# A change to a kernel

A Trainium2 kernel in raw Bass. Each change is traced through the code before it is run; then its result is given, and at the end why.

## The inputs

From the reference program:

~~~python
D_MODEL = 2048
BATCH = 1
SEQ = 256
DEPTH = 2
CHUNK = 64
Q_BLOCK = 128
ROPE_THETA = 10000.0
EPS = 1e-6
NEG_INF = -1e30
N_BRANCH = 4
BRANCH_WIDTH = 512
A_GROUPS = 4
A_GROUP_W = 128
A_WIDTH = A_GROUPS * A_GROUP_W
A_BLOCK = 128
B_HEADS = 4
B_Q_RANK = 512
B_KV_RANK = 256
B_NOPE = 128
B_ROPE = 64
B_V = 128
B_WIDTH = B_HEADS * B_V
C_HEADS = 4
C_HEAD_DIM = 128
C_WIDTH = C_HEADS * C_HEAD_DIM
C_IDX_HEADS = 8
C_IDX_DIM = 64
C_TOPK = 256
D_HEADS = 8
D_KV_HEADS = 2
D_HEAD_DIM = 64
D_WIDTH = D_HEADS * D_HEAD_DIM
D_WINDOW = 128
D_WINDOW_CHUNKS = D_WINDOW // CHUNK
IN_WIDTH = sum(w for _, w in IN_SPLITS)
kernel_name = "chunk_causal_hybrid_gated_parallel_mixers"
_drawn_inputs = setup_inputs
def setup_inputs(seed: int = 0) -> dict:
    key = jax.random.key(seed)
    ks = jax.random.split(key, 16)
    f32 = jnp.float32
    def nrm(k, shape, scale):
        return jax.random.normal(k, shape, f32) * scale
    return {
        "x": nrm(ks[0], (BATCH, SEQ, D_MODEL), 1.0),
        "pre_norm_g": 1.0 + nrm(ks[1], (DEPTH, D_MODEL), 0.02),
        "w_in": nrm(ks[2], (DEPTH, D_MODEL, IN_WIDTH), D_MODEL ** -0.5),
        "a_ln_g": 1.0 + nrm(ks[3], (DEPTH, A_WIDTH), 0.02),
        "a_w_s": nrm(ks[4], (DEPTH, A_GROUPS, A_BLOCK, A_BLOCK), A_BLOCK ** -0.5),
        "a_b_s": 1.0 + nrm(ks[5], (DEPTH, A_GROUPS, A_BLOCK), 0.02),
        "b_q_norm_g": 1.0 + nrm(ks[6], (DEPTH, B_Q_RANK), 0.02),
        "b_kv_norm_g": 1.0 + nrm(ks[7], (DEPTH, B_KV_RANK), 0.02),
        "b_w_uq": nrm(ks[8], (DEPTH, B_Q_RANK, B_HEADS, B_NOPE + B_ROPE), B_Q_RANK ** -0.5),
        "b_w_ukv": nrm(ks[9], (DEPTH, B_KV_RANK, B_HEADS, B_NOPE + B_V), B_KV_RANK ** -0.5),
        "c_ik_norm_g": 1.0 + nrm(ks[10], (DEPTH, C_IDX_DIM), 0.02),
        "d_sinks": nrm(ks[11], (DEPTH, D_HEADS), 0.5),
        "w_branch": nrm(ks[12], (DEPTH, N_BRANCH, BRANCH_WIDTH, D_MODEL), BRANCH_WIDTH ** -0.5),
        "w_out": nrm(ks[13], (DEPTH, D_MODEL, D_MODEL), D_MODEL ** -0.5),
        "post_norm_g": 1.0 + nrm(ks[14], (DEPTH, D_MODEL), 0.02),
    }
def setup_inputs(seed=0):
    import zlib
    import numpy as np
    out = dict(_drawn_inputs(seed))
    spreads = {}
    factors = {'a_ln_g': 3.243, 'a_b_s': 2.791, 'b_q_norm_g': 8.0, 'b_kv_norm_g': 6.114, 'd_sinks': 8.0}
    for name, (base, spread) in spreads.items():
        noise = np.random.default_rng([zlib.crc32(name.encode()), seed]).standard_normal(out[name].shape)
        drawn = base * np.exp(spread * noise) if base else spread * noise
        out[name] = __import__('jax').numpy.asarray(drawn.astype(out[name].dtype))
    for name, factor in factors.items():
        out[name] = (out[name] * factor).astype(out[name].dtype)
    return out
~~~

## The kernel

This version passes the check below. Parts that the changes do not touch are left out, as marked.

~~~python
from contextlib import ExitStack
import numpy as np
import concourse.bass as bass
from concourse import mybir
F32 = mybir.dt.float32
F32R = mybir.dt.float32r
BF16 = mybir.dt.bfloat16
I32 = mybir.dt.int32
ALU = mybir.AluOpType
ACT = mybir.ActivationFunctionType
AX_X = mybir.AxisListType.X
P = 128
DEPTH, SEQ, D_MODEL = 2, 256, 2048
TT = SEQ // P
KT = D_MODEL // P
CHUNK = 64
N_BRANCH, BW = 4, 512
# ... lines 18 to 26 left out
D_HEADS, D_KV, D_DIM = 8, 2, 64
D_FIRST = SEQ - 3 * CHUNK
EPS = 1e-6
# ... lines 30 to 39 left out
KC = 2
NW = 512
MG = 12
MW = MIX // MG
SLOTS = 4
WARM = 10
COLUMNS = DEPTH * (KT + A_GROUPS)
CPG = KT // KC
NG = D_MODEL // NW
# ... lines 49 to 56 left out
CHUNKS = OUT0 + NG * CPG
# ... lines 58 to 61 left out
DR_OUT = DR_GATE + GATES
DRAINS = DR_OUT + NG
PAIRS = 2
# ... lines 65 to 71 left out
DVE_STEPS = (["rn", "A1", "gelu", "vn", "zA", "Bn", "A2", "B1", "yA", "zB", "B3k", "ikn", "B3q", "B4max",
# ... lines 73 to 76 left out
HEADS = [f"hT{b}" for b in range(8)]
PE_ALL = [PE_STEPS, HEADS + PE_STEPS]
ACT_ALL = [HEADS[1:] + ACT_STEPS, HEADS + ACT_STEPS]
DVE_ALL = [["hT0a"] + HEADS[1:] + DVE_STEPS,
# ... lines 81 to 84 left out
        self.sem, self.layers, self.n = sem, layers, 0
        self.names = [name for names in layers for name in names]
    def did(self, name):
        assert self.names[self.n] == name, (self.names[self.n], name)
        self.n += 1
        return self.sem, 1
    def at(self, layer, name):
        return sum(len(names) for names in self.layers[:layer]) + self.layers[layer].index(name) + 1
def trunk(nc, x, x_t, w_in, a_ln_g, a_w_t, b_q_norm_g, b_kv_norm_g, b_w_uq, b_w_ukv,
          c_ik_norm_g, d_sinks, w_branch, w_out, post_norm_g, tables, masks, out):
    with ExitStack() as ctx:
        def sb(name, shape, dt=F32):
            return ctx.enter_context(nc.sbuf_tensor(name, shape, dt))
        def sem(name):
            return ctx.enter_context(nc.semaphore(name))
        wide = sb("wide", [P, TT, D_MODEL])
        area = sb("area", [P, TT, D_MODEL])
        lhs = sb("lhs", [P, 2, KT, SEQ], F32R)
        yT = sb("yT", [P, 2, 2, BKT, SEQ], F32R)
        raw = sb("raw", [P, SLOTS, KC * NW])
        w_hi = sb("w_hi", [P, SLOTS, KC * NW], F32R)
        w_lo = sb("w_lo", [P, SLOTS, KC * NW], F32R)
        proj = sb("proj", [P, TT, MIX])
        gate = sb("gate", [P, TT, NW])
        turned = sb("turned", [P, 12 * SEQ])
        tmp = sb("tmp", [P, 2, NW])
# ... lines 111 to 115 left out
        ms = sb("ms", [P, 4])
        rn = sb("rn", [P, TT])
        rn_half = sb("rn_half", [P, TT])
        rs = sb("rs", [P, 4])
        half = sb("half", [P, 4], I32)
        nt = sb("nt", [P, 4])
        mh = sb("mh", [P, 4])
        ss = sb("ss", [P, TT, NG])
        sq = sb("sq", [P, TT, NG])
# ... lines 125 to 133 left out
        ps = ctx.enter_context(nc.psum_tensor("ps", [P, 8, 512], F32))
        consts_loaded, x_stored, out_stored = sem("consts_loaded"), sem("x_stored"), sem("out_stored")
        head_ready = sem("head_ready")
        masks_loaded = sem("masks_loaded")
        out_ready = sem("out_ready")
        raw_loaded = [sem(f"raw_loaded{s}") for s in range(SLOTS)]
        hi_done, lo_done, mm_done = sem("hi_done"), sem("lo_done"), sem("mm_done")
        pool_lo = sem("pool_lo")
        act_drained, dve_drained = sem("act_drained"), sem("dve_drained")
        aw_loaded, gains_loaded, post_loaded = sem("aw_loaded"), sem("gains_loaded"), sem("post_loaded")
        res_loaded = [sem(f"res_loaded{n}") for n in range(NG)]
# ... lines 145 to 150 stand in the diff
        dve_s, pool_s = Steps(sem("dve_steps"), DVE_ALL), Steps(sem("pool_steps"), POOL_ALL)
        ident = tabs[:, 0:128]
        identb = mask[:, 0, 0:128]
        cos64 = tabs[:, 128:192].rearrange("p (t d) -> p t d", t=TT)
        sin64 = tabs[:, 192:256].rearrange("p (t d) -> p t d", t=TT)
# ... lines 156 to 159 left out
        def part(name, w, t=slice(None)):
            return proj[:, t, COL[name]:COL[name] + w]
        gelu_arg = wide[:, :, 0:2 * BW]
        lat_q = wide[:, :, 0:B_HEADS * QW]
        lat_kv = wide[:, :, 768:768 + B_HEADS * KVW]
        q_rope = wide[:, :, 1792:2048]
# ... lines 166 to 168 left out
        prob, probT = area[:, 0], area[:, 1]
        post_g = proj[:, 0, 0:D_MODEL]
# ... lines 171 to 179 left out
        def bank(b, a=0, n=512):
            return ps[:, b, a:a + n]
# ... lines 182 to 193 left out
        def wslot(buf, slot, shape):
            nk, n = shape
            return buf[:, slot].rearrange("p (k n) -> p k n", k=KC)[:, 0:nk, 0:n]
        def gcol(l, k):
            return proj[:, 0, x_at + k:x_at + k + 1] if l == 0 else gcols[:, l * KT + k:l * KT + k + 1]
        def lo_seen(eng, l, j):
            by_pool = l * len(POOL_LO) + len([i for i in POOL_LO if i <= j])
            if j in POOL_LO:
                eng.wait_ge(pool_lo, by_pool)
            else:
                eng.wait_ge(lo_done, l * CHUNKS + j + 1 - by_pool)
        def w_shape(j):
            if LATENT0 <= j < LATENT0 + LATENT // 2:
                return KC, B_HEADS * QW // 2
            if LATENT0 + LATENT // 2 <= j < LATENT0 + LATENT:
                return 1, B_HEADS * KVW // 2
            if j < GATE0:
                return KC, MW
            return KC, NW
        def load_residual(eng, src, n):
            c = slice(n * NW, (n + 1) * NW)
            eng.dma_start(area[:, :, c], src[0].rearrange("(t p) d -> p t d", p=P)[:, :, c]).then_inc(res_loaded[n], 16)
        block = ctx.enter_context(nc.Block())
        @block.sync
        def _(sp):
            def load(l, j, slot, src):
# ... lines 220 to 223 left out
                sp.dma_start(wslot(raw, slot, src.shape[1:]), src).then_inc(raw_loaded[slot], 16)
            def of(w, l, k0, nk, c0, n):
                return w[bass.ds(l, 1), k0 * P:(k0 + nk) * P, bass.ds(c0, n)].rearrange("a (k p) n -> p (a k) n", p=P)
            def load_xT(c):
                a, b = KC * c * SEQ, KC * (c + 1) * SEQ
                sp.dma_start(proj[:, 0, 1024 + a:1024 + b], x_t[:, COLUMNS + a:COLUMNS + b]).then_inc(xt_loaded[c], 16)
            def load_first(k):
                n = w_shape(0)[1]
                sp.dma_start(wslot(raw, 0, (KC, n))[:, k:k + 1], of(w_in, 0, k, 1, 0, n)).then_inc(
                    first_loaded if k == 0 else raw_loaded[0], 16)
            for l in range(DEPTH):
                def mix_groups(g0, n, j0):
                    for g in range(n):
                        for c in range(CPG):
                            if l == 0 and g0 == 0 and g == 0:
                                if c > 0:
                                    if c == 2:
                                        sp.wait_ge(first_loaded, 16)
                                    if c == 3:
                                        sp.wait_ge(raw_loaded[0], 16)
# ... lines 244 to 248 left out
                            if l == 0 and g0 == 0 and g == 1 and 1 <= c < 5:
                                w = slice((c - 1) * NW, c * NW)
                                sp.dma_start(wide[:, :, w], x[0].rearrange("(t p) d -> p t d", p=P)[:, :, w]).then_inc(x_loaded[c - 1], 16)
                            load(l, j0 + c + g * CPG, c % SLOTS, of(w_in, l, KC * c, KC, g0 * MW + g * MW, MW))
                mix_groups(0, LATENT_AT, 0)
                j = LATENT0
                for h in range(2):
                    for c in range(2):
                        n = B_HEADS * QW // 2
                        src = b_w_uq[bass.ds(l, 1), KC * c * P:KC * (c + 1) * P].rearrange(
                            "a (k p) h d -> p (a k) (h d)", p=P)[:, :, h * n:(h + 1) * n]
                        load(l, j, j % SLOTS, src)
                        j += 1
                for h in range(2):
                    for c in range(2):
# ... lines 264 to 266 left out
                        load(l, j, j % SLOTS, src)
                        j += 1
                mix_groups(LATENT_AT, MG - LATENT_AT, LATENT0 + LATENT)
                for g2 in range(GATES // 2):
                    for h in range(2):
                        for c in range(CG):
                            j = GATE0 + h * CG + c + g2 * (2 * CG)
                            if c < CPG:
                                src = of(w_in, l, KC * c, KC, g2 * (2 * NW) + (MIX + h * NW), NW)
                            else:
                                k0 = KC * (c - CPG)
                                src = w_branch[bass.ds(l, 1), bass.ds(g2 // 2, 1), k0 * P:(k0 + KC) * P,
                                               bass.ds((g2 % 2) * (2 * NW) + h * NW, NW)].rearrange(
                                    "a b (k p) n -> p (a b k) n", p=P)
                            load(l, j, (GATE0 + h * CG + c) % SLOTS, src)
                sp.wait_ge(dve_s.sem, dve_s.at(l, "yD"))
                if l > 0:
                    sp.wait_ge(x_stored, l * (NG * 16))
                for n in range(NG):
                    load_residual(sp, out if l > 0 else x, n)
# ... lines 287 to 302 stand in the diff
            def link(ins):
                links[0] += 1
                ins.then_inc(pool_link, 1)
                pool.wait_ge(pool_link, links[0])
            def rope(dst, src, cos, sin, t, heads, d, copies=1, step=None):
# ... lines 308 to 317 left out
                for i in range(copies):
                    pool.tensor_tensor(dst[i][:, :, 0], a[:, :, 0], b[:, :, 0], ALU.subtract)
                    last = pool.tensor_tensor(dst[i][:, :, 1], a[:, :, 1], b[:, :, 1], ALU.add)
# ... lines 321 to 323 left out
            pool.memset(tmp[:, 0, 8:16], 0.0).then_inc(act_drained, PAIRS)
            pool.memset(tmp[:, 0, 16:24], 0.0).then_inc(dve_drained, PAIRS)
            for l in range(DEPTH):
                def store(n):
                    c = slice(n * NW, (n + 1) * NW)
                    if n == 0:
                        pool.wait_ge(head_ready, l * 2)
                    else:
                        pool.wait_ge(dve_s.sem, dve_s.at(l, f"xn{n}"))
                    pool.sem_inc(pool_waited, 1)
                    pool.dma_start(out[0].rearrange("(t p) d -> p t d", p=P)[:, :, c], wide[:, :, c]).then_inc(x_stored, 16)
                if l == 0:
                    pool.wait_ge(mm_done, SLOTS + CPG)
                    pool.dma_start(mask_rows, masks).then_inc(masks_loaded, 16)
                    pool.dma_start(tabs[:], tables).then_inc(consts_loaded, 16)
                    pool.wait_ge(masks_loaded, 16)
# ... lines 340 to 349 stand in the diff
                    pool.wait_ge(act_s.sem, act_s.at(l, "ss"))
                    pool.wait_ge(x_stored, l * (NG * 16))
                pool.dma_start(a_wT[0:64], a_w_t[l, 0:64]).then_inc(aw_loaded, 16)
                pool.dma_start(a_wT[64:128, :, 64:128], a_w_t[l, 64:128, :, 64:128]).then_inc(aw_loaded, 16)
                for dst, src in ((g_ln, a_ln_g), (g_q, b_q_norm_g), (g_kv, b_kv_norm_g), (g_ik, c_ik_norm_g), (sink, d_sinks)):
                    pool.dma_start(dst, src[bass.ds(l, 1)].to_broadcast([P, src.shape[1]])).then_inc(gains_loaded, 16)
                pool.wait_ge(act_drained, l * DR_OUT + 4 + PAIRS)
                pool.wait_ge(dve_drained, l * DRAINS + 4 + PAIRS)
# ... lines 358 to 360 left out
                link(pool.tensor_scalar(gelu_arg, gelu_arg, GELU_C, 1.0, ALU.mult, ALU.add))
# ... lines 362 to 372 left out
                pool.wait_ge(act_drained, l * DR_OUT + LATENT_AT + 2 + PAIRS)
                pool.wait_ge(dve_drained, l * DRAINS + LATENT_AT + 2 + PAIRS)
# ... lines 375 to 382 left out
                pool.wait_ge(act_drained, l * DR_OUT + 14 + PAIRS)
                pool.wait_ge(dve_drained, l * DRAINS + 14 + PAIRS)
# ... lines 385 to 397 left out
                pool.wait_ge(act_drained, l * DR_OUT + DR_GATE + PAIRS)
                pool.wait_ge(dve_drained, l * DRAINS + DR_GATE + PAIRS)
# ... lines 400 to 409 left out
                for j in POOL_LO:
                    n, s = w_shape(j), j % SLOTS
                    pool.wait_ge(hi_done, l * CHUNKS + j + 1)
                    pool.tensor_tensor(wslot(w_lo, s, n), wslot(raw, s, n), wslot(w_hi, s, n).bitcast(F32),
                                       ALU.subtract).then_inc(pool_lo, 1)
                pool.wait_ge(dve_s.sem, dve_s.at(l, "yD"))
                pool.dma_start(post_g, post_norm_g[bass.ds(l, 1)].to_broadcast([P, D_MODEL])).then_inc(post_loaded, 16)
        @block.scalar
        def _(act):
            def split(l, j, jn=None):
                jn = j if jn is None else jn
                n, s = w_shape(jn), jn % SLOTS
                act.wait_ge(raw_loaded[s], (l * CHUNKS + (j - s)) * (16 // SLOTS) + 16)
                act.wait_ge(mm_done, l * CHUNKS + j + 1)
                act.activation(wslot(w_hi, s, n), wslot(raw, s, n), ACT.Copy).then_inc(hi_done, 1)
            def splits(l, a, b):
                for j in range(a, b):
                    split(l, j)
            def drain(l, q, dst, seen, scale=1.0):
                act.wait_ge(mm_done, l * CHUNKS + seen + 1 + SLOTS)
# ... lines 430 to 435 left out
            def softmax(t, heads, place, at, scale, first=0):
                width = P * (t + 1)
                for h in range(heads):
                    b, a = place(h, t)
                    last = act.activation(prob[:, at + h * width + first:at + (h + 1) * width],
                                          bank(b, a + first, width - first), ACT.Exp,
# ... lines 442 to 451 left out
            act.dma_start(xT[:, 1], x_t[:, COLUMNS + SEQ:COLUMNS + KC * SEQ]).then_inc(xt_loaded[0], 16)
            act.wait_ge(warm, 1)
            act.activation(ms[:, 0:1], sel[:, 0, 0:1], ACT.Copy)
            for l in range(DEPTH):
                def input_hi(b):
                    act.wait_ge(pe_s.sem, pe_s.at(l, f"hT{b}"))
                    for i in range(2):
                        k = 2 * b + i
                        last = act.activation(lhs[:, 0, k], bank(4 + b % 4, i * SEQ, SEQ), ACT.Copy, scale=gcol(l, k))
                    last.then_inc(*act_s.did(f"hT{b}"))
                def squares(part, c):
                    for t in range(TT):
                        last = act.activation(area[:, t, c], wide[:, t, c], ACT.Square, accum_out=ss[:, t, part:part + 1])
                    return last
                if l == 0:
                    n = w_shape(0)[1]
                    for k in range(KC):
                        act.wait_ge(first_loaded if k == 0 else raw_loaded[0], 16)
                        act.activation(wslot(w_hi, 0, (KC, n))[:, k], wslot(raw, 0, (KC, n))[:, k], ACT.Copy).then_inc(
                            first_hi if k == 0 else hi_done, 1)
                    act.wait_ge(first_x, 16)
                    act.activation(gcols[:], proj[:, 0, x_at:1024], ACT.Copy)
                    for c in range(1, CPG):
                        act.wait_ge(xt_loaded[c], 16)
                        for k in range(KC * c, KC * (c + 1)):
                            last = act.activation(lhs[:, 0, k], xT[:, k], ACT.Copy, scale=gcol(l, k))
# ... lines 478 to 487 stand in the diff
                    input_hi(4)
                    input_hi(5)
                    splits(l, 5, 7)
                    act.wait_ge(dve_s.sem, dve_s.at(l, "xn2"))
                    squares(0, slice(0, 3 * NW))
# ... lines 493 to 496 left out
                    squares(1, slice(3 * NW, D_MODEL)).then_inc(*act_s.did("ss"))
                for g in range(1, 5):
                    j = g * CPG
                    if l == 0 and g == 1:
                        splits(l, j, j + 1)
                        for i in range(NG):
                            splits(l, j + 1 + i, j + 2 + i)
                            act.wait_ge(x_loaded[i], 16)
                            last = squares(i, slice(i * NW, (i + 1) * NW))
# ... lines 506 to 574 left out
                for G in range(GATES):
# ... lines 576 to 581 left out
                    if G > 0:
                        splits(l, j + 1, j + 2)
                        act.wait_ge(mm_done, l * CHUNKS + (j - 3) + 1 + SLOTS)
                        if G == 1:
                            act.wait_ge(dve_s.sem, dve_s.at(l, "zD"))
                        else:
                            act.wait_ge(dve_drained, l * DRAINS + DR_GATE + G - 1 + PAIRS)
# ... lines 589 to 631 left out
                    if G in (0, 5):
                        name, buf, b0 = {0: ("yB", 1, 4), 5: ("yC", 0, 4)}[G]
                        for i in range(2):
                            turned_hi(l, name, b0 + i, yT[:, buf, 0, 2 * i:2 * i + 2].rearrange("p k s -> p (k s)"), 0.25, last=(i == 1))
# ... lines 636 to 660 left out
                    if G == GATES - 1:
                        for i in range(4):
                            turned_hi(l, "M0", 4 + i, lhs[:, 0, 2 * i:2 * i + 2].rearrange("p k s -> p (k s)"), last=(i == 3))
                j = OUT0
                act.wait_ge(mm_done, l * CHUNKS + (j - 3) + 1 + SLOTS)
                act.wait_ge(dve_drained, l * DRAINS + DR_OUT - 1 + PAIRS)
# ... lines 667 to 670 left out
                for i in range(2):
                    turned_hi(l, "M1", 4 + i, lhs[:, 0, 8 + 2 * i:10 + 2 * i].rearrange("p k s -> p (k s)"), last=(i == 1))
                splits(l, j + 2, j + 5)
                for i in range(2):
                    turned_hi(l, "M2", 6 + i, lhs[:, 0, 12 + 2 * i:14 + 2 * i].rearrange("p k s -> p (k s)"), last=(i == 1))
                splits(l, j + 5, j + 8)
                def out_squares(n):
                    act.wait_ge(mm_done, l * CHUNKS + OUT0 + (n + 1) * CPG + SLOTS)
                    b0 = (n % 2) * 2
                    act.activation(gate[:, 0], bank(b0), ACT.Square, accum_out=sq[:, 0, n:n + 1]).then_inc(*act_s.did(f"sq{n}0"))
                    act.wait_ge(dve_s.sem, dve_s.at(l, f"og{n}"))
                    act.activation(gate[:, 1], bank(b0 + 1), ACT.Square, accum_out=sq[:, 1, n:n + 1]).then_inc(*act_s.did(f"sq{n}1"))
                for n in range(1, NG):
                    j = OUT0 + n * CPG
# ... lines 685 to 690 stand in the diff
                act.activation(gate[:, 1], bank(3), ACT.Square, accum_out=sq[:, 1, 3:4]).then_inc(*act_s.did("sq31"))
                assert act_s.n == sum(len(names) for names in ACT_ALL[:l + 1])
        @block.vector
        def _(dve):
            links = [0]
            def link(ins):
                links[0] += 1
                ins.then_inc(dve_link, 1)
                dve.wait_ge(dve_link, links[0])
            def own_wait():
                dve.sem_inc(dve_waited, 1)
            def split(l, j, jn=None):
                jn = j if jn is None else jn
                if j in POOL_LO:
                    return
                n, s = w_shape(jn), jn % SLOTS
                dve.wait_ge(hi_done, l * CHUNKS + j + 1)
                dve.tensor_tensor(wslot(w_lo, s, n), wslot(raw, s, n), wslot(w_hi, s, n).bitcast(F32),
                                  ALU.subtract).then_inc(lo_done, 1)
            def splits(l, a, b):
                for j in range(a, b):
                    split(l, j)
# ... lines 713 to 720 stand in the diff
                for i in range(3):
                    for c in range(n):
                        yc = y[:, c:c + 1]
                        last = dve.scalar_tensor_tensor(out=a[:, c:c + 1], in0=yc, scalar=yc, in1=m[:, c:c + 1],
                                                        op0=ALU.mult, op1=ALU.mult)
                    link(last)
                    last = dve.scalar_tensor_tensor(out=y, in0=a, scalar=1.5, in1=y, op0=ALU.add, op1=ALU.mult)
                    if i < 2:
                        link(last)
                return last
            def mean_square(dst, v, n):
                return dve.tensor_tensor_reduce(gate[:, 0, 0:n], v, v, 1.0 / n, EPS,
                                                ALU.mult, ALU.add, dst)
            def turned_lo(l, name, b, dst, hi, scale=1.0, last=True):
                ins = dve.scalar_tensor_tensor(out=dst, in0=bank(b), scalar=scale, in1=hi.bitcast(F32),
                                               op0=ALU.mult, op1=ALU.subtract)
# ... lines 737 to 744 left out
            def times_silu(name, part_name):
                dve.wait_ge(act_s.sem, act_s.at(l, name))
                z = part(part_name, BW)
                dve.scalar_tensor_tensor(out=z, in0=gate[:], scalar=1.0, in1=z, op0=ALU.add, op1=ALU.mult).then_inc(*dve_s.did(name))
            def forbid(t, heads, place, part, first):
# ... lines 750 to 753 left out
                return dve.memset(scores[:, :, :, first:first + CHUNK], NEG)
            def row_max(l, t, heads, place, first=0):
                width = P * (t + 1)
                for b, hs in by_bank(place, heads, t):
                    last = dve.tensor_reduce(mx[:, t, hs[0]:hs[-1] + 1:hs[1] - hs[0]],
                                             bank(b, 0, len(hs) * width).rearrange("p (h s) -> p h s", h=len(hs))[:, :, first:],
                                             AX_X, ALU.max)
                return last
            def attended(name, dst, z, b0, heads, ts):
                dve.wait_ge(pe_s.sem, pe_s.at(l, name))
                for i, t in enumerate(ts):
                    r = rinv[:, t, 0:heads].unsqueeze(2).to_broadcast([P, heads, BW // heads])
                    link(dve.tensor_tensor(dst[:, t].rearrange("p (h d) -> p h d", h=heads),
                                           bank(b0 + i).rearrange("p (h d) -> p h d", h=heads), r, ALU.mult))
                    last = dve.tensor_tensor(dst[:, t], dst[:, t], z[:, t], ALU.mult)
                last.then_inc(*dve_s.did(name))
            def gate_over_sum(name, t):
                link(dve.tensor_tensor(sums[:, t], sums[:, t], ex[:, t], ALU.add))
# ... lines 772 to 774 left out
            def gated(name, t, b):
                dve.wait_ge(pe_s.sem, pe_s.at(l, name))
                dve.wait_ge(act_s.sem, act_s.at(l, f"zT{t}"))
                y = part("d_q", BW).rearrange("p i (k s) -> p i k s", k=2)[:, :, :, t * P:(t + 1) * P]
                dve.tensor_tensor(y, bank(b).rearrange("p (i k s) -> p i k s", i=2, k=2), y, ALU.mult).then_inc(*dve_s.did(name))
# ... lines 780 to 804 stand in the diff
                        k = 2 * b + i
                        last = dve.scalar_tensor_tensor(out=lhs[:, 1, k], in0=bank(4 + b % 4, i * SEQ, SEQ), scalar=gcol(l, k),
                                                        in1=lhs[:, 0, k].bitcast(F32), op0=ALU.mult, op1=ALU.subtract)
                    last.then_inc(*dve_s.did(f"hT{b}"))
                def xT_lo(k):
                    return dve.scalar_tensor_tensor(out=lhs[:, 1, k], in0=xT[:, k], scalar=gcol(l, k),
                                                    in1=lhs[:, 0, k].bitcast(F32), op0=ALU.mult, op1=ALU.subtract)
                def norm():
                    dve.wait_ge(act_s.sem, act_s.at(l, "ss"))
                    link(dve.tensor_reduce(ms[:, 0:TT], ss[:, :, 0:NG if l == 0 else 2], AX_X, ALU.add))
                    link(dve.tensor_scalar(ms[:, 0:TT], ms[:, 0:TT], 1.0 / D_MODEL, EPS, ALU.mult, ALU.add))
                    link(rsqrt(TT))
                    dve.tensor_scalar(rn_half[:], rs[:, 0:TT], 0.5, None, ALU.mult)
                    dve.tensor_copy(rn[:], rs[:, 0:TT]).then_inc(*dve_s.did("rn"))
                if l == 0:
                    n = w_shape(0)[1]
                    for k in range(KC):
                        dve.wait_ge(first_x if k == 0 else xt_loaded[0], 16)
                        link(dve.tensor_scalar(lhs[:, 0, k], xT[:, k], gcol(l, k), None, ALU.mult))
                        xT_lo(k)
                        dve.wait_ge(first_hi if k == 0 else hi_done, 1)
                        last = dve.tensor_tensor(wslot(w_lo, 0, (KC, n))[:, k], wslot(raw, 0, (KC, n))[:, k],
                                                 wslot(w_hi, 0, (KC, n))[:, k].bitcast(F32), ALU.subtract)
                        last.then_inc(*dve_s.did("hT0a") if k == 0 else (lo_done, 1))
                    for c in range(1, CPG):
                        dve.wait_ge(act_s.sem, act_s.at(l, f"hT{c}"))
                        for k in range(KC * c, KC * (c + 1)):
                            last = xT_lo(k)
                        last.then_inc(*dve_s.did(f"hT{c}"))
                        split(l, c)
                else:
# ... lines 836 to 843 stand in the diff
                    splits(l, 3, 5)
                    input_lo(4)
                    input_lo(5)
                    dve.wait_ge(dve_drained, l * DRAINS + PAIRS)
                    stream(3)
# ... lines 849 to 873 left out
                dve.scalar_tensor_tensor(out=u, in0=gelu_arg[:, :, 0:BW], scalar=1.0, in1=u, op0=ALU.add, op1=ALU.mult)
                link(dve.scalar_tensor_tensor(out=v, in0=gelu_arg[:, :, BW:2 * BW], scalar=1.0, in1=v, op0=ALU.add, op1=ALU.mult))
# ... lines 876 to 886 left out
                link(dve.tensor_scalar(ms[:, 0:2], mv[:, :, 1], 0.25, EPS, ALU.mult, ALU.add))
                link(rsqrt(2))
                link(dve.tensor_scalar(rs[:, 0:2], rs[:, 0:2], 0.5, None, ALU.mult))
                for t in range(TT):
                    last = dve.tensor_scalar(v[:, t], v[:, t], mv[:, t, 0:1], rs[:, t:t + 1], ALU.subtract, ALU.mult)
# ... lines 892 to 900 left out
                dve.wait_ge(act_drained, l * DR_OUT + 5 + PAIRS)
# ... lines 902 to 953 left out
                dve.wait_ge(act_drained, l * DR_OUT + 13 + PAIRS)
# ... lines 955 to 989 left out
                def sink_maxima(name, out_name, t):
                    dve.wait_ge(pe_s.sem, pe_s.at(l, name))
                    first = t * D_FIRST
# ... lines 993 to 1012 left out
                def select(name, t, r0, r1):
                    width = 128 * (t + 1)
                    first, dst = idx_score[:, t, 0:width], idx_work[:, t, 0:width]
# ... lines 1016 to 1024 left out
                def merge(G, ahead=lambda: None):
                    b, n = G // NG, G % NG
                    dve.wait_ge(act_drained, l * DR_OUT + DR_GATE + G + 1 + PAIRS)
                    dve.wait_ge(mm_done, l * CHUNKS + GATE0 + (G + 1) * CG + SLOTS)
                    cols = wide[:, :, n * NW:(n + 1) * NW]
# ... lines 1030 to 1036 left out
                    last.then_inc(dve_drained, 1)
                for G in range(GATES):
# ... lines 1039 to 1100 left out
                    if G == 9:
                        dve.wait_ge(act_s.sem, act_s.at(l, "yD"))
                        for i in range(2):
                            last = dve.scalar_tensor_tensor(out=both(yT[:, 1], 1, 2 * i), in0=part("d_q", BW, i), scalar=0.25,
                                                            in1=both(yT[:, 1], 0, 2 * i).bitcast(F32), op0=ALU.mult, op1=ALU.subtract)
# ... lines 1106 to 1128 left out
                    if G == GATES - 1:
                        dve.wait_ge(act_s.sem, act_s.at(l, "M0"))
                        for i in range(4):
                            turned_lo(l, "M0", 4 + i, both(lhs, 1, 2 * i), both(lhs, 0, 2 * i), last=(i == 3))
# ... lines 1133 to 1136 left out
                for i in range(2):
                    turned_lo(l, "M1", 4 + i, both(lhs, 1, 8 + 2 * i), both(lhs, 0, 8 + 2 * i), last=(i == 1))
                splits(l, j + 3, j + 5)
                dve.wait_ge(act_s.sem, act_s.at(l, "M2"))
                for i in range(2):
                    turned_lo(l, "M2", 6 + i, both(lhs, 1, 12 + 2 * i), both(lhs, 0, 12 + 2 * i), last=(i == 1))
                splits(l, j + 5, j + 8)
                def out_drain(n):
                    dve.wait_ge(mm_done, l * CHUNKS + OUT0 + (n + 1) * CPG + SLOTS)
                    dve.wait_ge(post_loaded, l * 16 + 16)
                    c, b0 = slice(n * NW, (n + 1) * NW), (n % 2) * 2
                    dve.tensor_tensor(wide[:, 1, c], bank(b0 + 1), post_g[:, c], ALU.mult).then_inc(*dve_s.did(f"og{n}"))
                    dve.wait_ge(act_s.sem, act_s.at(l, f"sq{n}0"))
                    dve.tensor_tensor(wide[:, 0, c], bank(b0), post_g[:, c], ALU.mult).then_inc(dve_drained, 1)
                for n in range(1, NG):
                    j = OUT0 + n * CPG
# ... lines 1153 to 1160 stand in the diff
                link(dve.tensor_scalar(ms[:, 0:TT], ms[:, 0:TT], 1.0 / D_MODEL, EPS, ALU.mult, ALU.add))
                dve.wait_ge(act_s.sem, act_s.at(l, "sq31"))
                link(dve.scalar_tensor_tensor(out=ms[:, 0:TT], in0=sq[:, :, NG - 1], scalar=1.0 / D_MODEL, in1=ms[:, 0:TT],
                                              op0=ALU.mult, op1=ALU.add))
                link(rsqrt(TT))
# ... lines 1166 to 1176 stand in the diff
                s = jn % SLOTS
                lo_seen(pe, l, j)
                wh, wl = wslot(w_hi, s, (nk, n)), wslot(w_lo, s, (nk, n))
                for k in range(nk):
                    for t in range(TT):
                        hi, lo = (left[:, i, k0 + k, t * P:(t + 1) * P] for i in range(2))
                        o = bank(b0 + t, 0, n)
                        a, z = first and k == 0, last and k == nk - 1
                        pe.matmul(o, hi, wh[:, k], start=a, stop=False)
                        pe.matmul(o, hi, wl[:, k], start=False, stop=False)
                        mm = pe.matmul(o, lo, wh[:, k], start=False, stop=z)
                mm.then_inc(mm_done, 1)
            def chunks(l, j0, left, n, b0, a, b, total=CPG):
                for c in range(a, b):
                    chunk(l, j0 + c, j0 + c, left, KC * c, KC, n, b0, c == 0, c == total - 1)
            def pair_free(l, q):
                pe.wait_ge(act_drained, l * DR_OUT + q + 1 + PAIRS)
                pe.wait_ge(dve_drained, l * DRAINS + q + 1 + PAIRS)
# ... lines 1195 to 1197 left out
            def turn_y(name, src, b0=4):
                for k in range(BKT):
                    for t in range(TT):
                        last = turn(b0 + k // 2, (k % 2) * SEQ + t * P, src[:, t, k * P:(k + 1) * P])
                last.then_inc(*pe_s.did(name))
            def turn_heads(b0, src, n):
                for k in range(n):
                    for t in range(TT):
                        last = turn(b0 + k // 2, (k % 2) * SEQ + t * P, src[:, t, k * P:(k + 1) * P])
# ... lines 1207 to 1209 left out
            def scores(t, heads, place, m, part, first=0):
                width = 128 * (t + 1)
                for b, hs in by_bank(place, heads, t):
                    if m is not None:
                        pe.matmul(bank(b, 0, len(hs) * width), identb, m.unsqueeze(1).to_broadcast([P, len(hs), width]),
                                  start=True, stop=True)
                return products(t, heads, place, part, m is None, first)
            def products(t, heads, place, part, fresh, first=0):
                width = 128 * (t + 1)
                begin = [hs[0] for _, hs in by_bank(place, heads, t)]
                for h in range(heads):
                    b, a = place(h, t)
                    q, k = part(h, t, slice(first, width))
                    mm = pe.matmul(bank(b, a + first, width - first), q, k, start=fresh and h in begin,
                                   stop=True, skip_group_check=True)
                return mm
# ... lines 1226 to 1235 left out
            def weigh(t, heads, b, at, d, value):
                for h in range(heads):
                    for k in range(t + 1):
                        i = h * (t + 1) + k
                        mm = pe.matmul(bank(b, h * d, d), probT[:, at + i * P:at + (i + 1) * P], value(k, h),
                                       start=(k == 0), stop=(k == t))
                return mm
            def weigh_turned(t, b):
                for i in range(BKT):
                    turn(b + 1, i * P, part("d_z", BW, t)[:, i * P:(i + 1) * P])
                for i in range(BKT):
                    for k in range(t + 1):
                        for h in (2 * i, 2 * i + 1):
                            at = (h * (t + 1) + k) * P
                            g = h // (D_HEADS // D_KV)
                            mm = pe.matmul(ps[half(h), b, i * P:(i + 1) * P], part("d_v", 128, k)[:, g * D_DIM:(g + 1) * D_DIM],
                                           probT[:, at:at + P], start=k == 0, stop=k == t)
                return mm
            def keep_clock(n):
                for i in range(n):
                    pe.matmul(bank(7), ident, tabs[:], start=True, stop=True)
# ... lines 1257 to 1259 left out
            for l in range(DEPTH):
                for c in range(CPG):
                    if l > 0 and c in (0, 1, 3, 5):
                        n = (c + 1) // 2
                        for b in (2 * n, 2 * n + 1):
                            if n == 0:
                                pe.wait_ge(head_ready, (l - 1) * 2 + b + 1)
# ... lines 1267 to 1277 left out
                    if l == 0 and c == 0:
                        for k in range(KC):
                            seen(dve_s, "hT0a") if k == 0 else lo_seen(pe, 0, 0)
                            n = w_shape(0)[1]
                            wh, wl = wslot(w_hi, 0, (KC, n))[:, k], wslot(w_lo, 0, (KC, n))[:, k]
                            for t in range(TT):
                                hi, lo = (lhs[:, i, k, t * P:(t + 1) * P] for i in range(2))
# ... lines 1285 to 1287 left out
                                mm = pe.matmul(o, lo, wh, start=False, stop=False)
                        mm.then_inc(mm_done, 1)
# ... lines 1290 to 1295 left out
                for g in range(5, 9):
                    j = g * CPG
                    b0 = 2 * (g % 2)
                    if g == 7:
# ... lines 1300 to 1302 left out
                        for t in range(TT):
                            for i in range(A_GROUPS):
                                mm = pe.matmul(bank(4 + t, i * P, P), a_wT[:, i], part("a_v", BW, t)[:, i * P:(i + 1) * P],
                                               start=True, stop=True)
                        mm.then_inc(*pe_s.did("A2"))
# ... lines 1308 to 1317 left out
                for h in range(2):
                    pair_free(l, 7 + h)
                    n = B_HEADS * QW // 2
                    b0 = 2 * ((9 + h) % 2)
# ... lines 1322 to 1324 left out
                for h in range(2):
                    pair_free(l, 9 + h)
                    n = B_HEADS * KVW // 2
                    b0 = 2 * ((11 + h) % 2)
# ... lines 1329 to 1331 left out
                for g in range(9, MG):
                    j = LATENT0 + LATENT + (g - 9) * CPG
                    q = g + LAT_GROUPS
                    b0 = 2 * (q % 2)
# ... lines 1336 to 1377 left out
                for G in range(GATES):
# ... lines 1379 to 1391 left out
                    if G == 2:
                        seen(act_s, "C2")
                        def index(t):
                            width = 128 * (t + 1)
                            for h in range(I_HEADS):
                                b, a = pair_place(h, t)
                                mm = pe.matmul(bank(b, a, width), ciqT[half(h), h // 2, t * P:(t + 1) * P],
# ... lines 1399 to 1432 left out
                    else:
                        pe.wait_ge(act_drained, l * DR_OUT + DR_GATE + G + PAIRS)
# ... lines 1435 to 1469 left out
                    chunks(l, j, lhs, NW, 0, 5, CPG)
                    if G == GATES - 1:
                        turn_heads(4, wide, 8).then_inc(*pe_s.did("M0"))
                    b = G // NG
                    if G % NG == 0:
# ... lines 1475 to 1477 left out
                    else:
                        pe.wait_ge(dve_drained, l * DRAINS + DR_GATE + G + PAIRS)
                    chunks(l, j + CPG, yT[:, b % 2], NW, 2, 0, CPB, CPB)
                seen(dve_s, "M0")
                turn_heads(4, wide[:, :, 2 * NW:3 * NW], 4).then_inc(*pe_s.did("M1"))
                for n in range(NG):
                    if n == 0:
                        pe.wait_ge(act_drained, l * DR_OUT + DR_OUT + PAIRS)
                    elif n == 1:
                        pe.wait_ge(dve_drained, l * DRAINS + DR_OUT + PAIRS)
                    else:
                        seen(act_s, f"sq{n - 2}1")
                        pe.wait_ge(dve_drained, l * DRAINS + DR_OUT + n - 1 + PAIRS)
                    j = OUT0 + n * CPG
                    b0 = 2 * (n % 2)
                    if n == 0:
                        chunks(l, j, lhs, NW, b0, 0, 3)
                        pe.wait_ge(dve_drained, l * DRAINS + DR_OUT + PAIRS)
                        turn_heads(6, wide[:, :, 3 * NW:4 * NW], 4).then_inc(*pe_s.did("M2"))
                        chunks(l, j, lhs, NW, b0, 3, 4)
                        seen(dve_s, "M1")
                        chunks(l, j, lhs, NW, b0, 4, 6)
                        seen(dve_s, "M2")
                        chunks(l, j, lhs, NW, b0, 6, CPG)
# ... lines 1502 to 1519 stand in the diff
    tab = np.zeros((P, 512), f)
    tab[:, 0:128] = np.eye(P, dtype=f)
    pos = np.arange(SEQ, dtype=f)
    for dim, at in ((64, 128), (128, 256)):
        inv = (f(1.0) / (f(10000.0) ** (np.arange(0, dim, 2, dtype=f) / f(dim)))).astype(f)
# ... lines 1525 to 1535 left out
def laid_out(inputs):
    a = {n: np.asarray(v) for n, v in inputs.items()}
    rows = a["pre_norm_g"].reshape(DEPTH * KT, P), a["a_b_s"].reshape(DEPTH * A_GROUPS, P)
# ... lines 1539 to 1541 left out
def kernel(**inputs):
# ... lines 1543 to 1551 left out
    args.append(nc.dram_tensor("out_0_dram", (1, SEQ, D_MODEL), F32, kind="ExternalOutput").ap())
# ... lines 1553 to 1555 left out
~~~

## The check

Each version is built for the chip and then run in the instruction-level simulator with its race detector on. The run must end, and the outputs must be finite and agree with the reference within bounds. A version can fail by a data race, a semaphore race, a deadlock, NaN or inf, wrong values, a read of memory that it has not written, or a refusal by the build. The simulator fills memory that was never written with NaN and refuses most reads of bytes that still belong to an earlier tile. The race detector takes semaphore waits and drains, with what follows from them, as order. Queue order serves between TensorE's matmuls and transposes, except in the row-tile case below; on another engine it does not order a compute instruction's write after an earlier compute instruction's read, whatever the distance. It also counts as data races, when nothing orders them, two engines on one PSUM bank and 32-partition quadrant, reads included; two matmuls from different row tiles of one tiling mode into one bank and quadrant; and two Pool instructions in which different Q7 cores both read or both write the same 16 partitions, the cores being counted from each operand's start partition. A wait on an engine's compute instruction covers its earlier compute instructions. Most reads of SBUF or PSUM bytes last written under another tensor's name are refused, padding included.

## Change 1, to the kernel above

~~~diff
--- before.py
+++ after.py
@@ -145,6 +145,7 @@
         xt_loaded = [sem(f"xt_loaded{c}") for c in range(CPG)]
         x_loaded = [sem(f"x_loaded{i}") for i in range(NG)]
         first_x, first_loaded, first_hi, warm = sem("first_x"), sem("first_loaded"), sem("first_hi"), sem("warm")
+        dve_last = sem("dve_last")
         dve_link, pool_link = sem("dve_link"), sem("pool_link")
         dve_waited, pool_waited = sem("dve_waited"), sem("pool_waited")
         pe_s, act_s = Steps(sem("pe_steps"), PE_ALL), Steps(sem("act_steps"), ACT_ALL)
@@ -287,16 +288,12 @@
                 for g in range(NG):
                     for c in range(CPG):
                         load(l, OUT0 + c + g * CPG, c % SLOTS, of(w_out, l, KC * c, KC, g * NW, NW))
-            for i in range(2):
-                c = slice(i * NW // 2, (i + 1) * NW // 2)
-                sp.wait_ge(head_ready, 2 * (DEPTH - 1) + i + 1)
-                sp.dma_start(out[0].rearrange("(t p) d -> p t d", p=P)[:, :, c], wide[:, :, c]).then_inc(out_stored, 16)
-            for n in range(1, NG):
-                for t in range(TT):
+            for t in range(TT):
+                for n in range(NG):
                     c = slice(n * NW, (n + 1) * NW)
-                    sp.wait_ge(out_ready, (n - 1) * TT + t + 1)
+                    sp.wait_ge(out_ready, t * NG + n + 1)
                     sp.dma_start(out[0, t * P:(t + 1) * P, c], wide[:, t, c]).then_inc(out_stored, 16)
-            sp.wait_ge(out_stored, (2 + (NG - 1) * TT) * 16)
+            sp.wait_ge(out_stored, TT * NG * 16)
         @block.gpsimd
         def _(pool):
             links = [0]
@@ -340,10 +337,6 @@
                     pool.sem_inc(pool_waited, 1)
                     pool.tensor_copy(mask[:], mask_rows).then_inc(*pool_s.did("mask"))
                 else:
-                    pool.wait_ge(hi_done, l * CHUNKS + 1)
-                    n = w_shape(0)
-                    pool.tensor_tensor(wslot(w_lo, 0, n), wslot(raw, 0, n), wslot(w_hi, 0, n).bitcast(F32),
-                                       ALU.subtract).then_inc(lo_done, 1)
                     for n in range(NG):
                         store(n)
                     pool.wait_ge(pe_s.sem, pe_s.at(l, "hT7"))
@@ -478,10 +471,9 @@
                         last.then_inc(*act_s.did(f"hT{c}"))
                         split(l, c)
                 else:
-                    splits(l, 0, 1)
                     input_hi(0)
                     input_hi(1)
-                    splits(l, 1, 3)
+                    splits(l, 2, 3)
                     input_hi(2)
                     input_hi(3)
                     splits(l, 3, 5)
@@ -685,6 +677,8 @@
                     splits(l, j, j + 4)
                     out_squares(n - 1)
                     splits(l, j + 4, j + 8)
+                if l + 1 < DEPTH:
+                    splits(l + 1, 0, 2)
                 act.wait_ge(pe_s.sem, pe_s.at(l, "out3"))
                 act.activation(gate[:, 0], bank(2), ACT.Square, accum_out=sq[:, 0, 3:4]).then_inc(*act_s.did("sq30"))
                 act.wait_ge(mm_done, (l + 1) * CHUNKS + SLOTS)
@@ -713,8 +707,9 @@
             def drain(l, q, dst, seen, scale=1.0):
                 dve.wait_ge(mm_done, l * CHUNKS + seen + 1 + SLOTS)
                 dve.tensor_scalar(dst, bank((q % 2) * 2 + 1, 0, dst.shape[-1]), scale, None, ALU.mult).then_inc(dve_drained, 1)
-            def rsqrt(n):
-                v, y, a, m = ms[:, 0:n], rs[:, 0:n], nt[:, 0:n], mh[:, 0:n]
+            def rsqrt(n, first=0):
+                cols = slice(first, first + n)
+                v, y, a, m = ms[:, cols], rs[:, cols], nt[:, cols], mh[:, cols]
                 dve.tensor_scalar(m, v, -0.5, None, ALU.mult)
                 link(dve.tensor_scalar(half[:, 0:n], v.bitcast(I32), 1, None, ALU.logical_shift_right))
                 link(dve.tensor_scalar(y.bitcast(I32), half[:, 0:n], -1.0, float(0x5f3759df), ALU.mult, ALU.add))
@@ -780,25 +775,23 @@
             rn_of_tile = rn[:, 1:2]
             def col(g):
                 return proj[:, 1, g * MW:(g + 1) * MW]
-            def residual(n, part=0, parts=1, each=None):
+            def residual(n, t, part=0, parts=1):
                 w = NW // parts
                 c = slice(n * NW + part * w, n * NW + (part + 1) * w)
-                for t in range(TT):
-                    last = dve.scalar_tensor_tensor(out=wide[:, t, c], in0=wide[:, t, c], scalar=rs[:, t:t + 1], in1=area[:, t, c],
-                                                    op0=ALU.mult, op1=ALU.add)
-                    if each is not None:
-                        last.then_inc(each, 1)
-                return last
+                return dve.scalar_tensor_tensor(out=wide[:, t, c], in0=wide[:, t, c], scalar=rs[:, t:t + 1], in1=area[:, t, c],
+                                                op0=ALU.mult, op1=ALU.add)
             dve.memset(sel[:], 0.0).then_inc(warm, 1)
             dve.memset(top[:], 0.0).then_inc(mm_done, SLOTS)
             def stream_head(count):
                 dve.wait_ge(res_loaded[0], count)
                 for i in range(2):
-                    residual(0, i, 2).then_inc(head_ready, 1)
+                    residual(0, 0, i, 2)
+                    residual(0, 1, i, 2).then_inc(head_ready, 1)
             for l in range(DEPTH):
                 def stream(n):
                     dve.wait_ge(res_loaded[n], l * 16)
-                    residual(n).then_inc(*dve_s.did(f"xn{n}"))
+                    residual(n, 0)
+                    residual(n, 1).then_inc(*dve_s.did(f"xn{n}"))
                 def input_lo(b):
                     dve.wait_ge(act_s.sem, act_s.at(l, f"hT{b}"))
                     for i in range(2):
@@ -836,8 +829,7 @@
                     input_lo(0)
                     input_lo(1)
                     stream(1)
-                    lo_seen(dve, l, 0)
-                    splits(l, 1, 3)
+                    splits(l, 2, 3)
                     input_lo(2)
                     input_lo(3)
                     stream(2)
@@ -1153,8 +1145,30 @@
                     splits(l, j, j + 4)
                     out_drain(n - 1)
                     splits(l, j + 4, j + 8)
+                if l + 1 < DEPTH:
+                    splits(l + 1, 0, 2)
                 def last_group(t):
                     return dve.tensor_tensor(wide[:, t, 3 * NW:], bank(2 + t), post_g[:, 3 * NW:], ALU.mult)
+                if l + 1 == DEPTH:
+                    for t in range(TT):
+                        m = ms[:, t:t + 1]
+                        link(dve.tensor_reduce(m, sq[:, t:t + 1, 0:NG - 1], AX_X, ALU.add))
+                        link(dve.tensor_scalar(m, m, 1.0 / D_MODEL, EPS, ALU.mult, ALU.add))
+                        if t == 0:
+                            dve.wait_ge(pe_s.sem, pe_s.at(l, "out3"))
+                        else:
+                            dve.wait_ge(mm_done, DEPTH * CHUNKS + SLOTS)
+                        last_group(t).then_inc(dve_last, 1)
+                        dve.wait_ge(act_s.sem, act_s.at(l, f"sq3{t}"))
+                        link(dve.scalar_tensor_tensor(out=m, in0=sq[:, t, NG - 1:NG], scalar=1.0 / D_MODEL, in1=m,
+                                                      op0=ALU.mult, op1=ALU.add))
+                        link(rsqrt(1, t))
+                        for n in range(NG):
+                            dve.wait_ge(res_loaded[n], DEPTH * 16)
+                            if n == NG - 1:
+                                dve.wait_ge(dve_last, t + 1)
+                            residual(n, t).then_inc(out_ready, 1)
+                    break
                 dve.wait_ge(act_s.sem, act_s.at(l, "sq30"))
                 last_group(0)
                 link(dve.tensor_reduce(ms[:, 0:TT], sq[:, :, 0:NG - 1], AX_X, ALU.add))
@@ -1166,11 +1180,7 @@
                 stream_head(l * 16 + 16)
                 last_group(1).then_inc(dve_drained, 1)
                 assert dve_s.n == sum(len(names) for names in DVE_ALL[:l + 1])
-            for n in range(1, NG):
-                if n == NG - 1:
-                    dve.wait_ge(dve_drained, DEPTH * DRAINS + PAIRS)
-                dve.wait_ge(res_loaded[n], DEPTH * 16)
-                residual(n, each=out_ready)
+            assert dve_s.n == sum(len(names) for names in DVE_ALL)
         @block.tensor
         def _(pe):
             def chunk(l, j, jn, left, k0, nk, n, b0, first, last):
@@ -1502,18 +1512,22 @@
                     elif n < NG - 1:
                         chunks(l, j, lhs, NW, b0, 0, CPG)
                     else:
-                        chunks(l, j, lhs, NW, b0, 0, CPG - 1)
-                        c = CPG - 1
-                        lo_seen(pe, l, CHUNKS - 1)
-                        wh, wl = (wslot(w, (j + c) % SLOTS, (KC, NW)) for w in (w_hi, w_lo))
-                        for t in range(TT):
+                        alone = SLOTS if l + 1 == DEPTH else 1
+                        chunks(l, j, lhs, NW, b0, 0, CPG - alone)
+                        for t, c in [(t, c) for t in range(TT) for c in range(CPG - alone, CPG)]:
+                            lo_seen(pe, l, j + c)
+                            wh, wl = (wslot(w, (j + c) % SLOTS, (KC, NW)) for w in (w_hi, w_lo))
                             for k in range(KC):
                                 hi, lo = (lhs[:, i, KC * c + k, t * P:(t + 1) * P] for i in range(2))
                                 pe.matmul(bank(b0 + t), hi, wh[:, k], start=False, stop=False)
                                 pe.matmul(bank(b0 + t), hi, wl[:, k], start=False, stop=False)
-                                mm = pe.matmul(bank(b0 + t), lo, wh[:, k], start=False, stop=k == KC - 1)
-                            mm.then_inc(*(pe_s.did("out3") if t == 0 else (mm_done, 1)))
-                keep_clock(4)
+                                mm = pe.matmul(bank(b0 + t), lo, wh[:, k], start=False, stop=c == CPG - 1 and k == KC - 1)
+                            if t == TT - 1:
+                                mm.then_inc(mm_done, 1)
+                            elif c == CPG - 1:
+                                mm.then_inc(*pe_s.did("out3"))
+                if l + 1 < DEPTH:
+                    keep_clock(4)
                 assert pe_s.n == sum(len(names) for names in PE_ALL[:l + 1])
 def constants():
     f = np.float32
~~~

### Trace

1. Hunks in diff order.
- New semaphore `dve_last`.
- SP: the final stores run t outer and n inner, waiting on `out_ready` at `t * NG + n + 1`. The `out_stored` total is `TT * NG * 16` = 128.
- Pool: the lo split of layer 1 chunk 0 is removed, with its `hi_done` wait.
- ACT: layer 1 now starts with `splits(l, 2, 3)`. `splits(l + 1, 0, 2)` is added at the end of layer 0, before the `out3` wait.
- DVE: `rsqrt(n, first)` takes a column offset. `residual` does one t per call, and `stream_head` and `stream` follow it. `lo_seen(dve, l, 0)` is removed. `splits(l + 1, 0, 2)` is added. A new per-t tail for the last layer ends in `break`.
- PE: the last output group finishes t = 0 for its last `alone` chunks before t = 1 (`alone` = 4 in the last layer). `keep_clock(4)` runs only in layer 0.

2. Can SP's counts be met? The DVE tail increments `out_ready` once per (t, n): 1..4 for t = 0 and 5..8 for t = 1. SP waits 1, 2, 3, 4, 5, 6, 7, 8 in the same order. Eight DMAs of 16 each give 128. `head_ready` in the last layer is no longer raised; the tail replaces it and SP no longer waits on it. The counts match.

3. Is `hi_done`/`lo_done` still complete for layer 1? ACT: chunks 0 and 1 come at the end of layer 0, 2 in `splits(l, 2, 3)`, then 3 and 4 as before. DVE does the same. The removed Pool increment for chunk 0 is replaced by DVE's, which makes DVE the only writer of `lo_done`, so no `lo_seen(dve, ...)` is needed to order increments. Chunk 0 is not in `POOL_LO`: its Pool increment went to `lo_done`, and layer 0 also used `lo_done` for it.

4. Does the early split overwrite a live slot? ACT's `split(1, 0)` waits `mm_done` at CHUNKS + 1. `mm_done` starts with SLOTS = 4, so this means CHUNKS - 3 chunks are done, chunk CHUNKS - 4 (slot 0) included. `split(1, 1)` likewise needs chunk CHUNKS - 3. Those increments come from PE in layer 0 with `alone` = 1, where chunks 0..6 of the group increment normally. Neither wait depends on work that ACT or DVE does later: the last chunk's splits came before. The DVE split waits `hi_done`, which follows ACT's waits. SP's guard lines in `load` are left out; the call order is unchanged.

5. Could the last PE group deadlock with `alone` = 4? Chunks 4..7 of the group stay without `mm_done` until t = 1. Splitting chunk 7 needs chunk 3 done, and `chunks(..., 0, 4)` increments for it. Four chunks occupy four slots, so all are resident at once. For t = 0, c = 4..7, and `out3` is raised at c = 7. For t = 1, each of c = 4..7 increments `mm_done`, a total of four. `start` was given at c = 0 for both banks, and `stop` falls at c = 7, k = 1. Bank 2 is complete at `out3` and bank 3 at the last `mm_done`.

6. Is `rsqrt(1, t)` sound? v, y, a and m are column t of `ms`, `rs`, `nt` and `mh`. `half[:, 0:1]` is shared between t = 0 and t = 1, but its reader, the y computation, is linked, so the second write follows it. The loop over c uses `y[:, c:c+1]` with n = 1. The final op is linked by the caller before `residual` reads `rs[:, t:t+1]`.

7. Which `sq` values does the tail read? At t = 0 it reads `sq[:, 0, 0:3]`; `out_drain(2)` waited `sq20`, which covers `sq00` and `sq10`. At t = 1 it reads `sq[:, 1, 0:3]`; the wait on `sq30` in t = 0 covers `sq21`, an earlier ACT instruction. Each column 3 read follows its `sq3{t}` wait. These reads are ordered.

8. Who touches PSUM bank 2 after `out3`? The group n = 3 has b0 = 2 * (3 % 2) = 2. ACT runs `act.wait_ge(pe_s.sem, pe_s.at(l, "out3"))` and then `act.activation(gate[:, 0], bank(2), ACT.Square, ...)`, incrementing `sq30`. In the new DVE tail, t = 0 runs `dve.wait_ge(pe_s.sem, pe_s.at(l, "out3"))` and then `last_group(t)`, which reads `bank(2 + t)` = bank 2 over all 128 partitions. Only after that read comes `dve.wait_ge(act_s.sem, act_s.at(l, f"sq3{t}"))`.

9. Does another line order them? Before `last_group(0)`, DVE's latest waits on ACT are `sq20` and hi splits, all before `sq30`. On the ACT side, between `out_squares(2)` and the Square of bank 2 stand only `splits(l, j + 4, j + 8)`, skipped next-layer splits, and the `out3` wait. None waits for `last_group`: `dve_last` is waited on by DVE alone. Both reads are released by the same PE increment. The old code waited `sq30` before `last_group(0)`, and this version moved that wait behind the read. The layer 0 path still keeps it.

10. Is read against read harmless? The Trainium skill's PSUM page says two engines on one bank and quadrant at once raise `PSUM_COLLISION`, ScalarE read with VectorE read included. The check counts it as a data race too. Nothing closes this one.

11. The same pattern occurs at t = 1. DVE waits `mm_done` at `DEPTH * CHUNKS + SLOTS` and reads bank 3; ACT waits `(l + 1) * CHUNKS + SLOTS`, the same value, and squares bank 3. The `sq31` wait again comes after the DVE read. This is a second unordered pair.

12. Remaining places. `wide[:, t, 3 * NW:]` from `last_group` is read in `residual(3, t)` after `dve_last` reaches t + 1. `wide` for n = 0..2 came from `out_drain`, covered by later links. `stream_head` issues both t halves before its increment, and that increment covers the earlier one. `break` skips the old assertion, and the same total is asserted after the loop. Operands remain legal: each DVE instruction takes one PSUM tensor.

13. Weighing: counts, slots and progress hold, so no hang or wrong value should come first. The two unordered ACT and DVE accesses to banks 2 and 3 in the last layer have no ordering line on any schedule. The expected failure is a PSUM bank conflict, first on bank 2 after `out3`.

Verdict before the run: it fails with a data race (chance of passing: 4 in 100).

### Result

The version failed with a data race.

~~~text
PsumBankConflict: PSUM bank conflict (core 0): Activation READ(ps) and the earlier DVE READ(ps) both use PSUM bank 2, partitions 0-31, and nothing orders them: the earlier instruction is DVE instruction #1233 and engine Activation is only synchronized with DVE instructions through #1230.
Prior Instruction I-6332 : DVE TensorTensor wait:S[pe_steps]>=64 out=[dt.float32@wide_set+1536:[[4096, 128], [1, 512]]] in=[dt.float32@ps_set+1024:[[4096, 128], [1, 512]], dt.float32@proj_set+1536:[[12048, 128], [1, 512]]] op=AluOpType.mult  update:S[dve_last]++1
Current Instruction I-3938 : ACT Activation wait:S[pe_steps]>=64 out=[dt.float32@gate_set:[[1024, 128], [1, 512]], dt.float32@sq_set+3:[[8, 128], [1, 1]]] in=[dt.float32@ps_set+1024:[[4096, 128], [1, 512]], 0, 1, 0] func=ActivationFunctionType.Square  update:S[act_steps]++1
~~~

## Trying a fix

Step 8 found this pair, and step 11 its twin on bank 3. Prior I-6332 is `last_group(0)`, DVE #1233; I-3938 is the Square raising `sq30`; Activation is synchronized only through #1230. The `sq3{t}` wait has to precede `last_group(t)`, which mends both.

~~~diff
--- before.py
+++ after.py
@@ -1159,6 +1159,6 @@
                         else:
                             dve.wait_ge(mm_done, DEPTH * CHUNKS + SLOTS)
+                        dve.wait_ge(act_s.sem, act_s.at(l, f"sq3{t}"))
                         last_group(t).then_inc(dve_last, 1)
-                        dve.wait_ge(act_s.sem, act_s.at(l, f"sq3{t}"))
                         link(dve.scalar_tensor_tensor(out=m, in0=sq[:, t, NG - 1:NG], scalar=1.0 / D_MODEL, in1=m,
                                                       op0=ALU.mult, op1=ALU.add))
~~~

With the wait first, each DVE read of bank 2 or 3 follows ACT's Square of that bank, on both passes of the tail. No count changes. ACT reaches `sq30` and `sq31` through PE increments without waiting for `last_group`, so no cycle appears. The `dve_last` wait still guards the read of `wide`. What remains is a second fault hidden by the first, perhaps around left-out guards of the early splits. Chance of passing: 88 in 100.

The patched version passed the check.

The pass shows that with the `sq3{t}` wait in front the check finds no race on banks 2 and 3, and no second fault around the early splits; the patched version was not run on a chip. The patch cures the fault. It gives up the overlap of `last_group(t)` with ScalarE's Square, and leaves the `out3` and `mm_done` waits before it redundant.

## Why change 1 failed

Two engines must not access one PSUM bank and quadrant unordered, even if both only read: the check states it, and the Trainium skill's PSUM page counts a ScalarE read against a VectorE read as a collision. Before the change, the `sq30` and `sq31` waits stood in front of the two `last_group` reads.

A chip has the hazard too: where such reads overlap, the page reports status 1004 and, mostly, wrong read data. The failing version was not run on a chip.

The trace in hindsight. The verdict before the run was right. Steps 8 and 9 decided it, and step 10 supplied the rule. Step 1 is wrong in one detail on which nothing rests: ACT's layer 1 now starts with `input_hi(0)` and `input_hi(1)`, and `splits(l, 2, 3)` follows them.

Step 5's recount holds: `mm_done` rises four times for chunks 4..7 when `alone` is 4. Step 2's eight stores of 16 give 128.

Step 11 named bank 3 at t = 1 as a second unordered pair. No run shows it separately; the patched version lacks it, because its `last_group(1)` follows the `sq31` wait. The counts, slots and progress of steps 2 to 5 concern lines that the patch leaves alone, and the patched version passed with them. Step 4 left the guard in `load` to unprinted lines.

To carry over. When one engine's access to PSUM is moved, check whether another engine accesses the same bank and 32-partition quadrant with nothing to order the two. Either may go first, but a wait or a drain, or what follows from one, must order them, since two reads collide as well.
